# A change to a kernel

A Trainium2 kernel in raw Bass. Each change is traced through the code before it is run; then its result is given, and at the end why.

## The inputs

From the reference program:

~~~python
D_MODEL = 1024
BATCH = 1
SEQ = 512
DEPTH = 2
DEC_BATCH = 1
DEC_SEQ = 512
PAST_LEN = 128
N_MIXERS = 2
N_A_LAYERS = (DEPTH + 1) // 2
N_B_LAYERS = DEPTH // 2
HEAD_DIM = 64
DILATION_PAIRS = ((128, 1), (512, 4), (2048, 16))
N_GROUPS_A = len(DILATION_PAIRS)
HEADS_PER_GROUP = 4
N_HEADS_A = N_GROUPS_A * HEADS_PER_GROUP
ATTN_WIDTH = N_HEADS_A * HEAD_DIM
CHUNK = 128
GATE_WIDTH = D_MODEL
N_SPATIAL_GROUPS = 8
SPATIAL_GROUP_WIDTH = GATE_WIDTH // N_SPATIAL_GROUPS
D_FF = 2816
CONV_WIDTH = 3
EPS = 1e-6
NEG_INF = -1e30
kernel_name = 'hybrid_dilated_attn_chunk_gmlp_encoder'
_drawn_inputs = setup_inputs
def setup_inputs(seed: int = 0) -> dict:
    key = jax.random.key(seed)
    ks = jax.random.split(key, 18)
    f32 = jnp.float32
    def nrm(k, shape, scale):
        return jax.random.normal(k, shape, f32) * scale
    def gain(k, shape):
        return 1.0 + 0.02 * jax.random.normal(k, shape, f32)
    return {
        'x_prompt': nrm(ks[0], (BATCH, SEQ, D_MODEL), 1.0),
        'x_sample': nrm(ks[1], (DEC_BATCH, DEC_SEQ, D_MODEL), 1.0),
        'attn_norm_g': gain(ks[2], (N_A_LAYERS, D_MODEL)),
        'attn_w_qkv': nrm(ks[3], (N_A_LAYERS, D_MODEL, 3 * ATTN_WIDTH), D_MODEL ** -0.5),
        'attn_q_norm_g': gain(ks[4], (N_A_LAYERS, HEAD_DIM)),
        'attn_k_norm_g': gain(ks[5], (N_A_LAYERS, HEAD_DIM)),
        'attn_w_o': nrm(ks[6], (N_A_LAYERS, ATTN_WIDTH, D_MODEL), ATTN_WIDTH ** -0.5),
        'gmlp_norm_g': gain(ks[7], (N_B_LAYERS, D_MODEL)),
        'gmlp_w_in': nrm(ks[8], (N_B_LAYERS, D_MODEL, 2 * GATE_WIDTH), D_MODEL ** -0.5),
        'gmlp_v_norm_g': gain(ks[9], (N_B_LAYERS, GATE_WIDTH)),
        'gmlp_w_spatial': nrm(ks[10], (N_B_LAYERS, N_SPATIAL_GROUPS, CHUNK, CHUNK), CHUNK ** -0.5),
        'gmlp_b_spatial': gain(ks[11], (N_B_LAYERS, N_SPATIAL_GROUPS, CHUNK)),
        'gmlp_w_out': nrm(ks[12], (N_B_LAYERS, GATE_WIDTH, D_MODEL), GATE_WIDTH ** -0.5),
        'ffn_norm_g': gain(ks[13], (DEPTH, D_MODEL)),
        'ffn_w_up': nrm(ks[14], (DEPTH, D_MODEL, 2 * D_FF), D_MODEL ** -0.5),
        'ffn_conv_w': nrm(ks[15], (DEPTH, CONV_WIDTH, 2 * D_FF), CONV_WIDTH ** -0.5),
        'ffn_conv_b': nrm(ks[16], (DEPTH, 2 * D_FF), 0.02),
        'ffn_w_down': nrm(ks[17], (DEPTH, D_FF, D_MODEL), D_FF ** -0.5),
    }
def setup_inputs(seed=0):
    import zlib
    import numpy as np
    out = dict(_drawn_inputs(seed))
    spreads = {}
    factors = {'attn_norm_g': 8.0,
     'attn_q_norm_g': 8.0,
     'attn_k_norm_g': 8.0,
     'gmlp_norm_g': 3.43,
     'gmlp_v_norm_g': 24.827,
     'gmlp_b_spatial': 24.855,
     'ffn_conv_b': 11.968,
     'ffn_norm_g': 8.0}
    for name, (base, spread) in spreads.items():
        noise = np.random.default_rng([zlib.crc32(name.encode()), seed]).standard_normal(out[name].shape)
        drawn = base * np.exp(spread * noise) if base else spread * noise
        out[name] = __import__('jax').numpy.asarray(drawn.astype(out[name].dtype))
    for name, factor in factors.items():
        out[name] = (out[name] * factor).astype(out[name].dtype)
    return out
~~~

## The kernel

This version passes the check below. Parts that the changes do not touch are left out, as marked.

~~~python
from contextlib import ExitStack
import concourse.bass as bass
from concourse import mybir
F32 = mybir.dt.float32
F32R = mybir.dt.float32r
ACT = mybir.ActivationFunctionType
ALU = mybir.AluOpType
AX_X = mybir.AxisListType.X
ds = bass.ds
P = 128
D = 1024
S = 512
KD = D // P
NS = 2
HD = 64
AW = 768
KO = AW // P
R = 4
FF = 2816
FT = FF // P
NLAYER = 2
EPS = 1e-6
QK_TILES = 2 * KO
# ... lines 24 to 26 left out
SLOPES = [2.0 ** (-8.0 * (h + 1) / 12) for h in range(12)]
KEYS = S + 2 * P
NUNIT = NS * 4 * R
# ... lines 30 to 49 left out
POS = {jq: n for n, jq in enumerate(ORDER)}
# ... lines 51 to 64 left out
def build(nc, xT, w_qkv, w_o, w_in, w_out, w_up, w_down, wsT, bs, vec, dist, squares, yT):
    with ExitStack() as ctx:
        def sem(name):
            return ctx.enter_context(nc.semaphore(name))
# ... lines 69 to 79 left out
        NV = vec.shape[1]
        v_sb, at = place("vectors", [P, NV], F32, at)
# ... lines 82 to 85 left out
        smax, at = place("score_max", [P, 3, 4], F32, at)
# ... lines 87 to 120 left out
        dist_sb, _ = place("dist_sb", [P, 9, P], F32, dist_at)
        owh, at = place("owh", [P, 2, KO, P], F32R, w_at)
        owl, at = place("owl", [P, 2, KO, P], F32R, at)
        ows, at = place("ows", [P, 2, KO, P], F32, at)
        tail1 = act1_at + KO * NS * S * 4
        z_sb, _ = place("z", [P, 2, KEYS], F32, tail1)
        z2_sb = rstd[:].rearrange("p s n -> p (s n)")[:, 0:KEYS]
        z_first = [place(f"z_first{q}", [P, KEYS], F32, w_at + 8 * q * KB)[0] for q in range(2)]
        xsum, _ = place("xsum", [P, 2, S], F32, tail1)
        pT, _ = place("pT", [P, 2, KEYS], F32, tail1 + KD * NS * S * 4)
        ffn_mem = []
        for layer, u_at, d_at in ((0, act2_at, act1_at), (1, act1_at, act2_at)):
# ... lines 133 to 136 left out
            spl = [place(f"spl{n}{q}", [P, 2, HALFK, P], F32R, r_at + a * KB)[0] for q, a in enumerate(spl_at)]
# ... lines 138 to 174 left out
        bank = ctx.enter_context(nc.psum_tensor("bank", [P, 8, S], F32))
        bank_flat = bank[:].rearrange("p b n -> p (b n)")
        G_ATTN, G_GMLP, G_FFN, G_V, G_QK = 0, 8, 16, 32, 40
        CW, CB = 52, 52 + NLAYER * 3 * 2 * FT
        def col(c):
            return v_sb[:, ds(c, 1)]
# ... lines 181 to 217 left out
        b_t = sem("b_t")
        b_hi = sem("b_hi")
        b_lo = sem("b_lo")
        cp_t1 = sem("cp_t1")
        cp_u2 = sem("cp_u2")
        cp_p5 = sem("cp_p5")
        c_add = sem("c_add")
        h_st = [sem(f"h_st{s}") for s in range(NS)]
        d_ld = [sem(f"d_ld{q}") for q in range(4)]
        d_hi = sem("d_hi")
        d_lo = sem("d_lo")
        d_used = sem("d_used")
        d_mm = sem("d_mm")
        x_add = sem("x_add")
        x_out = sem("x_out")
        x_back = sem("x_back")
        xg_hi = sem("xg_hi")
        xg_lo = sem("xg_lo")
        x_nat = sem("x_nat")
        sq_done = sem("sq_done")
        sq_add = sem("sq_add")
        v_stat = sem("v_stat")
        v_root = sem("v_root")
        v_rec = sem("v_rec")
        v_dg = sem("v_dg")
        v_row = sem("v_row")
        table_ld = sem("table_ld")
        st_sqrt = sem("st_sqrt")
        heads_set = sem("heads_set")
        qn_raw = sem("qn_raw")
        qn_high = sem("qn_high")
        qn_sq = sem("qn_sq")
        qn_sqrt = sem("qn_sqrt")
        qn_rec = sem("qn_rec")
# ... lines 252 to 259 stand in the diff
        t_mm = sem("t_mm")
        t_ev = sem("t_ev")
        pv_mm = sem("pv_mm")
        o_hi = sem("o_hi")
        o_lo = sem("o_lo")
        cv_mid = sem("cv_mid")
        cv_left = sem("cv_left")
        cv_done = sem("cv_done")
        silu = sem("silu")
        hid = sem("hid")
        u_gelu = sem("u_gelu")
        vv_ss = sem("vv_ss")
        vv_sum = sem("vv_sum")
        vv_sqrt = sem("vv_sqrt")
        vv_rec = sem("vv_rec")
        vv_done = sem("vv_done")
        y_f = sem("y_f")
        y_hi = sem("y_hi")
        y_lo = sem("y_lo")
        stored = sem("stored")
        block = ctx.enter_context(nc.Block())
        def u_group(t):
            return UP_U + (4 * t - 2 if t else 0)
        def gate_group(t):
            return UP_U + (4 * t + 4 if t < KD - 1 else 4 * KD - 2)
        def wout_group(r):
            return (r % 2, r // 2) if r < 4 else (r // 2, r % 2)
        def z_buf(n):
            if n < 2:
                return z_first[n][:]
            return z_sb[:, n % 3] if n % 3 < 2 else z2_sb
        def banks(j):
            z = j % 2
            return 5 * z, 5 * z + 1, 5 * z + 2, 3 + z
        def raw_landed(layer, j):
# ... lines 295 to 300 left out
        def _(sp):
# ... lines 302 to 313 left out
            def with_v_slab(sl):
# ... lines 315 to 319 left out
                if sl == 3:
                    for i, m in enumerate((ident, heads1, ones)):
# ... lines 322 to 325 left out
            def qk_load(t):
                for h in range(2):
                    to = (h if t % 3 == 0 else 1 - h) * HD
                    c = t * P + h * HD
                    sp.dma_start(qws[:, t % 2, :, to:to + HD], w_qk[:, :, c:c + HD]).then_inc(qk_ld[t % 2], 16)
# ... lines 331 to 335 left out
            sp.dma_start(dist_sb[:], dist).then_inc(dist_ld, 16)
# ... lines 337 to 367 left out
                for s in range(NS):
                    sp.wait_ge(h_st[s], 16 * (layer * NUP + k + 1))
                m = ffn_mem[layer]["tile"][n % 4]
                sp.dma_start(m["hw"][:], hidden[layer, k]).then_inc(d_ld[n % 4], 16)
                sp.dma_start(m["ww"][:], w_down[layer, k * P:(k + 1) * P, w * S:(w + 1) * S]) \
                    .then_inc(d_ld[n % 4], 16)
            def ffn_loads(layer):
                raw_load(layer, 0)
                for m in range(KD):
                    if layer == 0:
                        sp.wait_ge(x_nat, 2 * m + 2)
                    else:
                        sp.wait_ge(dn_ev, BANKS + DN_WOUT + (4 if m < 2 else 2 * m + 2))
                    sp.dma_start(x_kept[layer, m], x[:, m].rearrange("p s n -> p (s n)")).then_inc(x_out, 16)
                    if m == 0 and layer == 0:
                        sp.wait_ge(pv_mm, NUNIT)
                        raw_load(layer, 1)
                if layer == 1:
                    sp.wait_ge(dn_mm, DN_WOUT + KD * NS)
                    raw_load(layer, 1)
                for j in range(NUP):
                    if j == NUP - 1:
                        tile_load(layer, 0)
                        tile_load(layer, 1)
                    if j:
                        store(layer, j - 1)
                    if j + 2 < NUP:
                        raw_load(layer, j + 2)
                    if j == PLAIN + 2:
                        sp.wait_ge(b_lo, NB * (layer + 1))
                        for m in range(KD):
                            sp.dma_start(x[:, m].rearrange("p s n -> p (s n)"), x_kept[layer, m]).then_inc(x_back, 16)
                tile_load(layer, 2)
                tile_load(layer, 3)
# ... lines 402 to 408 stand in the diff
                    return
                tile_used(sp, 0, NTILE - 1)
                for q in range(2):
                    sp.dma_start(u_first_ld[q][:], w_in_v[:, :, q * P:(q + 1) * P]).then_inc(wt_ld[q], 16)
                sp.dma_start(ws_sb[:], wsT).then_inc(gml_ld, 16)
                sp.dma_start(bs_sb[:], bs).then_inc(gml_ld, 16)
            sp.wait_ge(sp_lo, NENT)
            slabs(gws, w_in_v, D, GH, NSLAB_V, (0, 0, 1, 1), with_gv_slab)
            sp.wait_ge(vs_split, NSLAB_V + NSLAB)
            for t in range(2, 2 * KD):
                sp.wait_ge(wt_split, WT_U + t - 1)
                w, c = (w_in_v, t) if t < KD else (w_out_v, t - KD)
                sp.dma_start(mws[:, t % 2], w[:, :, c * P:(c + 1) * P]).then_inc(wt_ld[t % 2], 16)
            sp.wait_ge(wt_split, WT_WOUT + KD)
            ffn_loads(1)
            for i, (m, s) in enumerate(GROUPS):
                sp.wait_ge(x_add, len(GROUPS) + i + 1)
                sp.dma_start(yT[m, :, s], x[:, m, s]).then_inc(stored, 16)
            sp.wait_ge(stored, 16 * KD * NS)
        @block.tensor
        def _(pe):
            mm = nc.tensor.matmul
            def passes(out, wh, wl, ah, al, first, last):
                mm(out, wh, ah, start=first, stop=False)
                mm(out, wh, al, start=False, stop=False)
                return mm(out, wl, ah, start=False, stop=last)
            def up_group(n, b, wh, wl, act, s, kn=KD, ring=None):
                pe.wait_ge(up_ev, n + 1)
                for k in range(kn):
                    last = passes(bank[:, b], wh[:, k], wl[:, k], act[0][:, k, s], act[1][:, k, s],
                                  k == 0, k == kn - 1)
                last.then_inc(up_mm, 1)
            def stats(n, s, adds, cols):
                pe.wait_ge(sq_add, adds)
# ... lines 443 to 501 left out
            def gv_tokens(step):
                for p in range(NPASS):
                    s = p % 2
                    for k in range(KD):
                        sl = KD * p + k
                        pe.wait_ge(vs_split, NSLAB_V + sl + 1)
                        for c in range(NT):
# ... lines 509 to 511 left out
                            if k == 0:
# ... lines 513 to 518 left out
                                elif p == 1:
                                    pe.wait_ge(dn_ev, BANKS + DN_WOUT)
                            o = bank[:, b]
                            xh, xl = actQ[0][:, k, s, c * P:(c + 1) * P], actQ[1][:, k, s, c * P:(c + 1) * P]
                            mm(o, xh, gwh[:, sl % 4], start=(k == 0), stop=False)
                            mm(o, xh, gwl[:, sl % 4], start=False, stop=False)
                            last = mm(o, xl, gwh[:, sl % 4], start=False, stop=(k == KD - 1))
                            if k == KD - 1:
                                last.then_inc(v_mm, 1)
                        if k < KD - 1:
                            last.then_inc(vs_used, 1)
                        if p == 0:
                            step(k)
            for b in range(BANKS):
                pe.wait_ge(up_ev, b + 1)
                pe.wait_ge(dn_ev, b + 1)
            v_tokens()
            pe.wait_ge(heads_set, 1)
            pe.wait_ge(v_ev, NPASS * NT - NT)
            for r in range(4):
                qk_group(0, 0, r)
                if r == 1:
                    pe.wait_ge(v_ev, NPASS * NT)
                if r:
                    qk_norm(0, r - 1)
            with pe.Fori(1, QK_TILES // 2 - 1) as j:
                for r in range(4):
                    qk_group(j * 4, j * 2, r)
                    qk_norm(j * 4, r - 1)
            for r in range(2):
                qk_group(QK_TILES * NS - 4, QK_TILES - 2, r)
                qk_norm(QK_TILES * NS - 4, r - 1)
            units = [(s, j, rho) for s in range(NS) for j in range(4) for rho in range(R)]
            def scores(n):
                s, j, rho = units[n]
                if n == 0:
                    pe.wait_ge(up_ev, UP_U + 2)
                    pe.wait_ge(dn_ev, BANKS + DN_QKN + QK_TILES)
# ... lines 557 to 563 stand in the diff
                    qs = qk[rows, g + KO * (j // 2), s, mine]
                    k_tile = KO // 2 + g + KO * (j // 2)
                    if g == 0:
                        mm(bank[:, 0, :], qs, qk[rows, k_tile, s, :], start=True, stop=True)
                    else:
                        last = mm(bank[:, 1, (g - 1) * P:g * P], qs, qk[rows, k_tile, s, mine],
                                  start=True, stop=True)
                last.then_inc(s_mm, 1)
            def turn(n):
                pe.wait_ge(z_done, n + 1)
                if n == 0:
                    pe.wait_ge(up_ev, BANKS + UP_U)
                if n >= 1:
                    pe.wait_ge(t_ev, n)
                for b in range(KEYS // P):
                    last = nc.tensor.transpose(bank_flat[:, 2 * S + b * P:2 * S + (b + 1) * P],
                                               z_buf(n)[:, b * P:(b + 1) * P], ident[:])
                last.then_inc(t_mm, 1)
            def values(n):
                s, j, rho = units[n]
                pair = (n // R) % 2
                pe.wait_ge(t_ev, n + 1)
                if n == 0:
                    pe.wait_ge(dn_ev, BANKS + DN_WO - 2)
                if n == R:
                    pe.wait_ge(qn_sqrt, QK_TILES * NS)
                if rho == 0 and n >= 2 * R:
                    pe.wait_ge(o_lo, 2 * (n // R) - 2)
                pt = pT[:, n % 2]
                mine = slice(rho * P, (rho + 1) * P)
                b0, b1 = 4 + 2 * pair, 5 + 2 * pair
                rows = slice(HD * (j % 2), HD * (j % 2) + HD)
                def near(c):
                    return mm(bank[0:HD, b0, mine], vt[:, s, c, j * HD:(j + 1) * HD], pt[:, c * P:(c + 1) * P],
                              start=(c == 0), stop=(c == NT - 1), skip_group_check=True)
                def far(g):
                    h = 4 * g + j
                    out = bank[HD:P, b0, mine] if g == 1 else bank[rows, b1, mine]
                    return mm(out, vt[:, s, rho, h * HD:(h + 1) * HD],
                              pt[:, S + (g - 1) * P:S + g * P], start=True, stop=True, skip_group_check=True)
                near(0)
                far(1)
                near(1)
                far(2)
                near(2)
                near(3).then_inc(pv_mm, 1)
            def wo_group(j, r, ks=range(KO)):
# ... lines 611 to 614 left out
                for k in ks:
                    last = passes(bank[:, 4 + (DN_WO + r) % 4], owh[:, q, k], owl[:, q, k],
                                  act1h[:, k, s], act1l[:, k, s], k == 0, k == KO - 1)
                if ks[-1] == KO - 1:
                    last.then_inc(dn_mm, 1)
            for n in range(NUNIT + 3):
                if n < NUNIT:
# ... lines 622 to 628 left out
                if 0 <= n - 2 < NUNIT:
# ... lines 630 to 634 left out
                if n == NUNIT:
                    pe.wait_ge(o_lo, 2 * (2 * 4 - 1))
                    wo_group(0, 0, range(2))
            wo_group(0, 0, range(2, KO))
# ... lines 639 to 801 left out
        def _(act):
# ... lines 803 to 805 left out
            def ring_hi(tile, stage, wh, used=None, q=None):
                q = tile % 2 if q is None else q
# ... lines 808 to 811 left out
                if used is not None:
                    act.wait_ge(used[0], used[1])
                A(wh[:, q], stage[:, q], ACT.Copy).then_inc(wt_hi, 1)
            act.dma_start(v_sb[:], vec).then_inc(const_ld, 16)
            act.wait_ge(eps_set, 1)
            A(rstd_col[:, 0, 0:1], eps[:, 0:1], ACT.Copy).then_inc(table_ld, 1)
            act.wait_ge(const_ld, 16)
            def slab_hi(sl, stage, wh, n0):
                act.wait_ge(vs_ld[sl % 4], 16 * ((n0 + sl) // 4 + 1))
                slab_wait(act, sl, n0)
                A(wh[:, sl % 4], stage[:, sl % 4], ACT.Copy).then_inc(vs_hi, 1)
            def x_hi(k):
                if k == 0:
                    act.wait_ge(x_first_ld, 16)
                    A(act1h[:, 0, 0], x[:, 0, 0], ACT.Copy, scale=col(G_ATTN)).then_inc(x_first_hi, 1)
                    act.wait_ge(x_ld[0], 16)
                    A(act1h[:, 0, 1], x[:, 0, 1], ACT.Copy, scale=col(G_ATTN)).then_inc(xg_hi, 1)
                else:
                    act.wait_ge(x_ld[k], 16)
                    A(act1h[:, k], x[:, k], ACT.Copy, scale=col(G_ATTN + k)).then_inc(xg_hi, 1)
            for k, sl in V_ORDER:
                if sl is not None:
                    slab_hi(sl, vws, vwh, 0)
                if k is not None:
# ... lines 836 to 841 left out
            A(rstd_col[:].rearrange("p s c -> p (s c)"), bank[:, NS * NT - 1, VH:VH + NS * NT], ACT.Sqrt,
              scale=1.0 / D, bias=eps[:, 0:1]).then_inc(v_root, 1)
            def root(n, width):
                act.wait_ge(dn_mm, n + 1)
                b = bank[:, 4 + n % 4, 0:width]
                A(b, b, ACT.Sqrt, scale=1.0 / D, bias=eps[:, 0:1]).then_inc(st_sqrt, 1)
            def v_out(h, b):
# ... lines 849 to 852 left out
                A(vt[:, s, c, h * VH:(h + 1) * VH], bank[:, b, 0:VH], ACT.Copy, scale=rstd_col[:, s, c:c + 1]) \
                    .then_inc(v_ev, 1)
                if h == 0:
                    A(rstd[:, s, c * P:(c + 1) * P], bank[:, b, VH:S], ACT.Copy).then_inc(v_row, 1)
            def token_ev(p, dst, width, func):
                half, s = p // 2, p % 2
                for c in range(NT):
                    act.wait_ge(v_mm, NS * 2 * NT + p * NT + c + 1)
                    A(dst[:, s, c, half * width:(half + 1) * width], bank[:, 4 * s + c, 0:width], func,
                      scale=rstd_col[:, s, c:c + 1]).then_inc(v_ev, 1)
            for sl in range(KD, NSLAB_V):
                if sl == KD + 4:
                    for q in range(2):
                        ring_hi(q, qws, qwh)
                slab_hi(sl, vws, vwh, 0)
                if sl == KD + 2:
                    for b in range(NS * NT):
                        v_out(0, b)
            for b in range(NS * NT):
                v_out(1, b)
            def qk_step(n0, r, split, sqrt):
                if sqrt:
                    qk_sqrt(n0 + (r - 1), (r - 1) % 4)
                act.wait_ge(up_ev, n0 + (BANKS + r + 1))
                A(sq[:], sumsq[:, r % 2], ACT.Square).then_inc(qn_raw, 1)
                act.wait_ge(qn_raw, n0 + (r + 1))
                A(sq_high[:], sq[:], ACT.Copy).then_inc(qn_high, 1)
                if split and r % 2 == 1:
                    q = r // 2
                    act.wait_ge(qk_ld[q], n0 * 8 + 64)
                    act.wait_ge(up_mm, n0 + (r + 1))
                    A(qwh[:, q], qws[:, q], ACT.Copy).then_inc(wt_hi, 1)
            def qk_sqrt(n, r):
                act.wait_ge(dn_mm, n + (DN_QKN + 1))
                b = bank[:, 4 + (DN_QKN + r) % 4]
                A(b, b, ACT.Sqrt, scale=1.0 / HD, bias=eps[:, 0:1]).then_inc(qn_sqrt, 1)
            act.wait_ge(mat_ld, 16 * 3)
            A(heads1_r[:], heads1[:], ACT.Copy).then_inc(heads_set, 1)
            for r in range(4):
                qk_step(0, r, True, r > 0)
            with act.Fori(1, QK_TILES // 2 - 1) as j:
                for r in range(4):
# ... lines 895 to 904 stand in the diff
                act.wait_ge(qn_raw, QK_TILES * NS - 1 + g)
# ... lines 906 to 913 stand in the diff
                        act.wait_ge(pv_mm, u - 1)
                    A(pT[:, u % 2], bank_flat[:, 2 * S:2 * S + KEYS], ACT.Copy).then_inc(t_ev, 1)
# ... lines 916 to 927 stand in the diff
                    late_square(0)
                if n == 3:
                    act.wait_ge(dn_mm, QK_TILES * NS)
                    for g in range(2):
                        A(late_roots[g][:], bank[:, 6 + g], ACT.Sqrt, scale=1.0 / HD, bias=eps[:, 0:1]) \
                            .then_inc(qn_sqrt, 1)
                if n in (8, 9):
                    if n == 8:
                        act.wait_ge(up_mm, UP_U)
                    ring_hi(WT_WO + n - 8, ows, owh)
                u = n - 3
                if u >= 0 and u % R == R - 1:
                    s, j = u // (4 * R), (u // R) % 4
                    pair = (u // R) % 2
                    rows = slice(HD * (j % 2), HD * (j % 2) + HD)
                    act.wait_ge(pv_mm, u + 1)
                    A(act1h[:, j, s], bank[:, 4 + 2 * pair], ACT.Copy).then_inc(o_hi, 1)
                    A(act1h[rows, 4 + j // 2, s], bank[rows, 5 + 2 * pair], ACT.Copy).then_inc(o_hi, 1)
            def wo_body(j, split):
                for q in range(2):
                    for s in range(NS):
                        r = 2 * q + s
                        resid_x(j * 4 + (DN_WO + r), j * 2 + q, s, actQ, G_FFN, j * 4 + (8 + r),
                                j * 4 + (SQ_1 + r), s)
                    if split:
                        act.wait_ge(wt_ld[q], j * 16 + 32)
                        act.wait_ge(dn_mm, j * 4 + (DN_WO + 2 * q + 2))
                        A(owh[:, q], ows[:, q], ACT.Copy).then_inc(wt_hi, 1)
            def resid_x(n, m, s, dst, gain, xg_n, sq_n, perm):
                added = value(n + (BANKS + 1))
                act.wait_ge(const_ld, 16)
                act.wait_ge(dn_ev, added)
                A(xv(m, s, True), xsum[:, perm].rearrange("p (r i) -> p r i", r=R), ACT.Copy).then_inc(x_nat, 1)
                back = value(xg_n + (1 - 8))
                act.wait_ge(const_ld, 16)
                act.wait_ge(x_nat, back)
                resid_n(m, s, dst, gain, sq_n)
# ... lines 965 to 967 left out
            def resid_hi(m, s, dst, gain):
                A(dst[0][:, ds(m, 1), s].rearrange("p o n -> p (o n)"), xv(m, s), ACT.Copy,
                  scale=col(m + gain)).then_inc(xg_hi, 1)
# ... lines 971 to 975 left out
            def resid_n(m, s, dst, gain, sq_n):
                resid_hi(m, s, dst, gain)
# ... lines 978 to 980 left out
            def ffn(layer):
# ... lines 982 to 984 left out
                def hi(n):
                    j, o = ORDER[n]
                    kind = o if j < PLAIN else WEIGHT[o]
                    if kind >= S1:
                        act.wait_ge(w_sum, 4 * (v0 + j - PLAIN) + kind - S1 + 1)
                        src = mem["sums"][:, kind - S1]
                    else:
                        act.wait_ge(raw_ld[j % 2], raw_landed(layer, j))
                        src = mem["raw"][j % 2][:, kind]
                    if n >= RING:
                        act.wait_ge(prod, w0 + n - RING + 1)
                    elif n >= 2:
                        act.wait_ge(dn_mm, (DN_WOUT if layer else DN_WO) + KD * NS)
                    A(mem["spl"][n % RING][:, 0], src, ACT.Copy).then_inc(sp_hi, 1)
                def done(j, o):
                    act.wait_ge(prod, w0 + POS[j, o] + 1)
                def copy_t1(j):
# ... lines 1002 to 1004 left out
                    A(t1, bank[:, banks(j)[0]], ACT.Copy).then_inc(cp_t1, 1)
                def copy_u2(j):
                    done(j, P6)
                    act.wait_ge(c_add, adds_before(layer, j))
                    A(u2, bank[:, banks(j)[0]], ACT.Copy).then_inc(cp_u2, 1)
                def copy_p5(j):
# ... lines 1011 to 1013 left out
                    A(sumsq[:, j % 2], bank[:, banks(j)[2]], ACT.Copy).then_inc(cp_p5, 1)
                def mid(j, q):
# ... lines 1016 to 1020 left out
                    elif q < 3:
# ... lines 1022 to 1027 left out
                    A(dst, bank[:, (b, d, c, a)[q]], ACT.Identity, scale=col(tap),
                      bias=col(CB + layer * 2 * FT + tile)).then_inc(cv_mid, 1)
# ... lines 1030 to 1032 left out
                def part(o, src):
                    A(bh[o][:], src, ACT.Copy).then_inc(b_hi, 1)
# ... lines 1035 to 1037 left out
                def first_jobs():
# ... lines 1039 to 1042 left out
                    A(rstd_col[:].rearrange("p s c -> p (s c)"), bank[:, 6, 0:NS * NT], ACT.Sqrt, scale=1.0 / D,
                      bias=eps[:, 0:1]).then_inc(st_root, 1)
                    act.wait_ge(x_out, 16 * KD * (layer + 1))
                    act.wait_ge(xg_lo, KD + 32 * layer + 16)
                    for k in range(HALFK):
                        A(x[:, k, 1], x[:, k, 1], ACT.Copy, scale=col(G_FFN + layer * KD + k)).then_inc(b_gain, 1)
                    hi(5)
                    for s in range(NS):
                        act.wait_ge(st_row, layer * NS + s + 1)
                        A(rstd[:, s], bank[:, 5 - s], ACT.Copy).then_inc(st_copy, 1)
                    for k in range(KD):
                        act.wait_ge(b_norm, layer * 12 + k + 1)
                        A(bh[(P1, P2)[k // HALFK]][:, k % HALFK], x[:, k, 0], ACT.Copy).then_inc(b_hi, 1)
# ... lines 1056 to 1129 left out
                def tile_hi(n):
                    m = mem["tile"][n % 4]
                    act.wait_ge(d_ld[n % 4], 32 * (layer * NTILE // 4 + n // 4 + 1))
                    A(m["hh"][:], m["hw"][:], ACT.Copy).then_inc(d_hi, 1)
                    A(m["wh"][:], m["ww"][:], ACT.Copy).then_inc(d_hi, 1)
# ... lines 1135 to 1170 left out
            def v_norm(s):
# ... lines 1172 to 1179 left out
                A(vrs[:, s], vrs[:, s], ACT.Sqrt, scale=1.0 / D, bias=eps[:, 0:1]).then_inc(vv_sqrt, 1)
            for sl in range(4, NSLAB):
# ... lines 1182 to 1189 left out
                if sl in (24, 25):
                    q = sl % 2
                    act.wait_ge(wt_ld[q], 16 * ((WT_U - QK_TILES) // 2) + 16)
                    A(u_first[q][:, 0], u_first_ld[q][:], ACT.Copy).then_inc(wt_hi, 1)
# ... lines 1194 to 1207 left out
            for s in range(NS):
                for k in range(KD):
# ... lines 1210 to 1213 left out
                    A(act2h[:, k, s], u_sb[:, k, s], ACT.Copy).then_inc(y_hi, 1)
# ... lines 1215 to 1226 left out
        def _(dve):
# ... lines 1228 to 1232 left out
            def ring_lo(tile, stage, wh, wl):
                q = tile % 2
                dve.wait_ge(wt_hi, tile + 1)
                lo(wl[:, q], stage[:, q], wh[:, q]).then_inc(wt_split, 1)
            for i in range(BANKS):
                V.memset(smax[:, 0, i:i + 1], 0.0).then_inc(up_ev, 1)
            for i in range(BANKS):
                V.memset(smax[:, 1, i:i + 1], 0.0).then_inc(dn_ev, 1)
            V.memset(eps[:], EPS).then_inc(eps_set, 1)
            dve.wait_ge(const_ld, 16)
            def xg(out, xt, g, high):
                return V.scalar_tensor_tensor(out=out, in0=xt, scalar=g, in1=f(high), op0=ALU.mult,
                                              op1=ALU.subtract)
            def slab_lo(sl, stage, wh, wl, n0):
                dve.wait_ge(vs_hi, n0 + sl + 1)
                lo(wl[:, sl % 4], stage[:, sl % 4], wh[:, sl % 4]).then_inc(vs_split, 1)
            def input_square(k):
                dve.wait_ge(sq_done, k + 1)
                if k == 0:
                    V.tensor_copy(sumsq[:], xsq[:, 0]).then_inc(sq_add, 1)
                else:
                    dve.wait_ge(sq_add, k)
                    V.tensor_tensor(sumsq[:], sumsq[:], xsq[:, k % 4], ALU.add).then_inc(sq_add, 1)
            def x_lo(k):
                if k == 0:
                    dve.wait_ge(x_first_hi, 1)
                    xg(act1l[:, 0, 0], x[:, 0, 0], col(G_ATTN), act1h[:, 0, 0]).then_inc(x_first_lo, 1)
                    dve.wait_ge(xg_hi, 1)
                    xg(act1l[:, 0, 1], x[:, 0, 1], col(G_ATTN), act1h[:, 0, 1]).then_inc(xg_lo, 1)
                else:
                    dve.wait_ge(xg_hi, k + 1)
                    xg(act1l[:, k], x[:, k], col(G_ATTN + k), act1h[:, k]).then_inc(xg_lo, 1)
            for k, sl in V_ORDER:
                if sl is not None:
# ... lines 1267 to 1272 stand in the diff
                    input_square(KD - 1)
            def inverse(n, out, nst):
                dve.wait_ge(st_sqrt, nst + 1)
                width = out.shape[-1]
                V.reciprocal(out, bank[:, 4 + n % 4, 0:width]).then_inc(dn_ev, 1)
            dve.wait_ge(v_root, 1)
            V.reciprocal(rstd_col[:], rstd_col[:]).then_inc(v_rec, 1)
            dve.wait_ge(v_rec, 1)
            dve.wait_ge(mat_ld, 16 * 3)
            for s in range(NS):
                V.tensor_tensor(v_diag[:, s], ident[:].unsqueeze(1).to_broadcast([P, NT, P]),
                                rstd_col[:, s].unsqueeze(2).to_broadcast([P, NT, P]), ALU.mult).then_inc(v_dg, 1)
            for sl in range(KD, NSLAB_V):
                slab_lo(sl, vws, vwh, vwl, 0)
                if sl == KD + 5:
                    for q in range(2):
                        ring_lo(q, qws, qwh, qwl)
            def qk_norm(n, r, m):
                s = r % 2
                dve.wait_ge(qn_sqrt, n + 1)
                b = bank[:, 4 + (DN_QKN + r) % 4]
                V.reciprocal(b, b).then_inc(qn_rec, 1)
                dve.wait_ge(qn_rec, n + 1)
                V.scalar_tensor_tensor(out=qk[:, ds(m, 1), s].rearrange("p o n -> p (o n)"), in0=sumsq[:, s],
                                       scalar=col(m + G_QK), in1=b, op0=ALU.mult, op1=ALU.mult) \
                    .then_inc(dn_ev, 1)
            def qk_step(n0, m0, r, split, norm):
                dve.wait_ge(up_mm, n0 + (r + 1))
                s = r % 2
                if not (isinstance(n0, int) and n0 + r < 2):
                    dve.wait_ge(dn_ev, n0 + (BANKS + DN_QKN + r - 1))
                V.tensor_tensor(sumsq[:, s], bank[:, r], rstd[:, s], ALU.mult).then_inc(up_ev, 1)
                if norm:
                    qk_norm(n0 + (r - 1), (r - 1) % 4, m0 + (r - 1) // 2)
                if split and r % 2 == 1:
                    q = r // 2
# ... lines 1309 to 1314 stand in the diff
                for r in range(4):
                    qk_step(j * 4, j * 2, r, True, True)
# ... lines 1317 to 1325 stand in the diff
                if n == 2:
                    dve.wait_ge(up_ev, BANKS + UP_U)
                if n == 3:
                    dve.wait_ge(up_mm, UP_U)
# ... lines 1330 to 1349 stand in the diff
                    unit(n)
                if n == NUNIT:
                    norm(n - 1)
                if n in (9, 10):
                    ring_lo(WT_WO + n - 9, ows, owh, owl)
                if n == 1:
                    qk_norm(QK_TILES * NS - 3, 1, QK_TILES - 2)
                if n < 2:
                    r = QK_TILES * NS - 2 + n
                    dve.wait_ge(up_mm, r + 1)
                    dve.wait_ge(dn_ev, BANKS + DN_QKN + r - 1)
                    V.tensor_tensor(sumsq[:, n], bank[:, 2 + n], rstd[:, n], ALU.mult).then_inc(up_ev, 1)
                if n in LATE_HALF:
                    g, h = LATE_HALF[n]
                    half = slice(h * S // 2, (h + 1) * S // 2)
                    dve.wait_ge(qn_sqrt, QK_TILES * NS - 1 + g)
                    V.reciprocal(late_roots[g][:, half], late_roots[g][:, half]).then_inc(qn_half, 1)
                    if h:
                        dve.wait_ge(qn_half, 2 * g + 2)
                        V.scalar_tensor_tensor(out=qk[:, QK_TILES - 1, g], in0=sumsq[:, g],
                                               scalar=col(G_QK + QK_TILES - 1), in1=late_roots[g][:],
                                               op0=ALU.mult, op1=ALU.mult).then_inc(dn_ev, 1)
                u = n - 4
                if u >= 0 and u % R == R - 1:
                    s, j = u // (4 * R), (u // R) % 4
                    pair = (u // R) % 2
                    rows = slice(HD * (j % 2), HD * (j % 2) + HD)
                    dve.wait_ge(o_hi, 2 * (u // R) + 2)
                    lo(act1l[:, j, s], bank[:, 4 + 2 * pair], act1h[:, j, s]).then_inc(o_lo, 1)
                    lo(act1l[rows, 4 + j // 2, s], bank[rows, 5 + 2 * pair], act1h[rows, 4 + j // 2, s]) \
                        .then_inc(o_lo, 1)
            def tile(t, m, s):
                return t[:, ds(m, 1), s].rearrange("p o n -> p (o n)")
            def resid_lo(m, s, dst, gain, xg_n):
                dve.wait_ge(xg_hi, xg_n + 1)
                xg(tile(dst[1], m, s), tile(x, m, s), col(m + gain), tile(dst[0], m, s)).then_inc(xg_lo, 1)
            def wo_body(j, split):
                for r in range(4):
# ... lines 1388 to 1394 left out
                    V.tensor_tensor(xsum[:, s], bank[:, 4 + (DN_WO + r) % 4], tile(x, j * 2 + q, s), ALU.add) \
# ... lines 1396 to 1402 left out
            dve.wait_ge(t_mm, NUNIT)
            with dve.Fori(0, KD // 2 - 1) as j:
                wo_body(j, True)
            def ffn(layer):
# ... lines 1407 to 1409 left out
                def w_lo(n):
                    j, o = ORDER[n]
                    kind = o if j < PLAIN else WEIGHT[o]
                    src = mem["sums"][:, kind - S1] if kind >= S1 else mem["raw"][j % 2][:, kind]
                    dve.wait_ge(sp_hi, w0 + n + 1)
                    lo(mem["spl"][n % RING][:, 1], src, mem["spl"][n % RING][:, 0]).then_inc(sp_lo, 1)
                def norm(k, s, r):
                    V.scalar_tensor_tensor(out=x[:, k, s], in0=x[:, k, s], scalar=col(G_FFN + layer * KD + k), in1=r,
                                           op0=ALU.mult, op1=ALU.mult).then_inc(b_norm, 1)
                def part(o, src, n):
                    dve.wait_ge(b_hi, layer * NB + n)
                    lo(bl[o][:], src, bh[o][:]).then_inc(b_lo, 1)
# ... lines 1422 to 1427 left out
                def scaled(j, half):
                    a, b, c, d = banks(j)
                    done(j, (A12, A22)[half])
                    for s, e in enumerate(((b, c), (d, a))[half]):
                        V.tensor_tensor(bank[:, e], bank[:, e], rstd[:, s ^ half], ALU.mult).then_inc(c_add, 1)
                def c11(j):
# ... lines 1434 to 1436 left out
                    V.tensor_tensor(bank[:, b], bank[:, b], t1, ALU.add).then_inc(c_add, 1)
                def c22(j):
# ... lines 1439 to 1441 left out
                    V.tensor_tensor(bank[:, d], bank[:, a], sumsq[:, j % 2], ALU.add).then_inc(c_add, 1)
                def c12(j):
# ... lines 1444 to 1446 left out
                    V.tensor_tensor(bank[:, c], bank[:, c], u2, ALU.add).then_inc(c_add, 1)
                def taps(j, q):
# ... lines 1449 to 1451 left out
                    src = bank[:, (b, d, c, a)[q]]
                    dst = (yg[:, 0], hb[:, 1], yg[:, 1], hb[:, 0])[q]
                    dve.wait_ge(cv_mid, n + 1)
                    V.scalar_tensor_tensor(out=dst[:, 1:S], in0=src[:, 0:S - 1], scalar=col(tap),
                                           in1=dst[:, 1:S], op0=ALU.mult, op1=ALU.add).then_inc(cv_left, 1)
                    dve.wait_ge(cv_left, n + 1)
                    V.scalar_tensor_tensor(out=dst[:, 0:S - 1], in0=src[:, 1:S], scalar=col(tap + 4 * FT),
                                           in1=dst[:, 0:S - 1], op0=ALU.mult, op1=ALU.add).then_inc(cv_done, 1)
                def gated_hidden(j, s):
                    dve.wait_ge(silu, (u0 + j) * 2 + s + 1)
                    dve.wait_ge(cv_done, (u0 + j) * 4 + (2 if s else 4))
                    V.tensor_tensor(hb[:, s], bank[:, banks(j)[1 + s]], hb[:, s], ALU.mult).then_inc(hid, 1)
# ... lines 1464 to 1466 left out
                def first_jobs():
# ... lines 1468 to 1473 left out
                    for s in range(NS):
                        V.tensor_tensor(mem["dg"][:, s], ident[:].unsqueeze(1).to_broadcast([P, NT, P]),
                                        rstd_col[:, s].unsqueeze(2).to_broadcast([P, NT, P]), ALU.mult) \
# ... lines 1477 to 1570 left out
                def evict(i):
# ... lines 1572 to 1575 left out
                    V.tensor_tensor(x[:, m, s], bank[:, i % 8], x[:, m, s], ALU.add).then_inc(x_add, 1)
# ... lines 1577 to 1622 left out
            def v_norm(s):
                dve.wait_ge(vv_ss, 8 * (s + 1))
                V.tensor_tensor(vrs[:, s], vss[:, s, :, 0], vss[:, s, :, 1], ALU.add).then_inc(vv_sum, 1)
# ... lines 1626 to 1628 left out
                for c in range(NT):
                    V.tensor_scalar(gv_sb[:, s, c], gv_sb[:, s, c], vrs[:, s, c:c + 1], None, ALU.mult) \
# ... lines 1631 to 1633 left out
            def u_evict(t):
                for s in range(NS):
                    n = u_group(t) + s
                    dve.wait_ge(up_mm, n + 1)
                    V.tensor_tensor(u_sb[:, t, s], bank[:, n % 4], rstd[:, s], ALU.mult).then_inc(up_ev, 1)
                if t < KD - 1:
                    ring_lo(WT_U + t + 2, mws, mwh, mwl)
            def gated(t, s):
# ... lines 1642 to 1646 left out
                V.scalar_tensor_tensor(out=st, in0=bank[:, n % 4].rearrange("p (c n) -> p c n", c=NT),
                                       scalar=col(G_V + t),
                                       in1=bs_sb[:, t:t + 1].to_broadcast([P, NT, P]),
                                       op0=ALU.mult, op1=ALU.add).then_inc(up_ev, 1)
                dve.wait_ge(up_ev, BANKS + n + 1)
                dve.wait_ge(u_gelu, 2 * t + s + 1)
                V.tensor_tensor(u_sb[:, t, s], u_sb[:, t, s], sumsq[:, s], ALU.mult).then_inc(y_f, 1)
# ... lines 1654 to 1679 left out
            for r in range(KD * NS):
# ... lines 1681 to 1685 left out
                V.tensor_tensor(x[:, m, s], bank[:, 4 + n % 4], x[:, m, s], ALU.add).then_inc(dn_ev, 1)
# ... lines 1687 to 1695 left out
        def _(pool):
            G = nc.gpsimd
            def add(n, m, s, square):
# ... lines 1699 to 1701 left out
                else:
                    pool.wait_ge(sq_add, n)
                    G.tensor_tensor(sumsq[:, s], sumsq[:, s], square, ALU.add).then_inc(sq_add, 1)
            def by_tile(n0, first=1):
                with pool.Fori(first, KD) as m:
                    for s in range(NS):
                        add(m * NS + (n0 + s), 1, s, sq[:])
# ... lines 1709 to 1711 left out
            def ffn(layer):
                mem = ffn_mem[layer]
                w0, v0 = layer * NENT, layer * NWIN
                def s_sum(j, kind, after):
                    out = mem["sums"][:, kind - S1]
                    a, b, op = {S1: (A21, A22, ALU.add), S2: (S1, A11, ALU.subtract), S3: (A11, A21, ALU.subtract),
# ... lines 1718 to 1721 left out
                    if after is not None:
# ... lines 1723 to 1728 left out
                G.tensor_tensor(x[:, 0:HALFK, 1], x[:, 0:HALFK, 1], rstd[:, 1:2].to_broadcast([P, HALFK, S]),
                                ALU.mult).then_inc(b_norm12, 1)
# ... lines 1731 to 1745 left out
            for s in range(NS):
                add(SQ_1 + s, 0, s, sq[:])
            by_tile(SQ_1)
            ffn(0)
            for i, (m, s) in enumerate(GROUPS):
                add(SQ_2 + i, m, s, squares2[:, i % 2])
            for r in range(4):
                add(SQ_3 + r, *wout_group(r), sq[:])
            by_tile(SQ_3, 2)
            ffn(1)
def kernel(x_prompt, x_sample, attn_norm_g, attn_w_qkv, attn_q_norm_g, attn_k_norm_g, attn_w_o,
# ... lines 1757 to 1769 left out
    vec = c(np.concatenate(
        [cols(attn_norm_g), cols(gmlp_norm_g), cols(ffn_norm_g), cols(gmlp_v_norm_g)]
        + ([gq] * (KO // 2) + [gk] * (KO // 2)) * 2 + [cols(ffn_conv_w), cols(ffn_conv_b)], axis=1))
    wo = np.asarray(attn_w_o)[0].reshape(3, 4, HD, D)
    wo = c(np.concatenate([wo[:2].transpose(1, 0, 2, 3).reshape(8 * HD, D), wo[2].reshape(4 * HD, D)]))
# ... lines 1775 to 1780 left out
    far = 1e33
    blocks = []
    for d in range(3, -4, -1):
        t = np.abs(4 * (i - k) + d)
        blocks.append(np.where(t <= 64, t, far))
    t = np.abs(i - k)
    blocks.append(np.where(t <= 64, 4 * t, far))
    blocks.append(np.where(t % 4 == 0, 4 * t, far))
    dist = c(np.stack(blocks, axis=1).astype(np.float32))
    squares = c(np.stack([np.eye(P), np.kron(np.eye(2), np.ones((HD, HD))), np.ones((P, P))])
# ... lines 1791 to 1802 left out
~~~

## The check

Each version is built for the chip and then run in the instruction-level simulator with its race detector on. The run must end, and the outputs must be finite and agree with the reference within bounds. A version can fail by a data race, a semaphore race, a deadlock, NaN or inf, wrong values, a read of memory that it has not written, or a refusal by the build. The simulator fills memory that was never written with NaN and refuses most reads of bytes that still belong to an earlier tile.

## Change 1, to the kernel above

~~~diff
--- before.py
+++ after.py
@@ -252,8 +252,8 @@
         qn_half = sem("qn_half")
         s_mm = sem("s_mm")
         z_seg = sem("z_seg")
-        z_max = sem("z_max")
-        z_nmax = sem("z_nmax")
+        q_scaled = sem("q_scaled")
+        dist_scaled = sem("dist_scaled")
         z_exp = sem("z_exp")
         z_rec = sem("z_rec")
         z_done = sem("z_done")
@@ -402,7 +402,7 @@
                 store(layer, NUP - 1)
                 for n in range(4, NTILE):
                     tile_load(layer, n)
-            sp.wait_ge(z_seg, 3 * NUNIT)
+            sp.wait_ge(z_seg, 2 * NUNIT)
             ffn_loads(0)
             def with_gv_slab(sl):
                 if sl != 7:
@@ -557,7 +557,7 @@
                 if n in (2 * R, 6 * R):
                     pe.wait_ge(dn_ev, BANKS + DN_WO - (1 if n == 2 * R else 0))
                 if n >= 1:
-                    pe.wait_ge(z_seg, 3 * n)
+                    pe.wait_ge(z_seg, 2 * n)
                 mine = slice(rho * P, (rho + 1) * P)
                 for g in range(3):
                     rows = slice(HD, P) if (j % 2) ^ (g > 0) else slice(0, HD)
@@ -895,10 +895,6 @@
                     qk_step(j * 4, r, True, True)
             for r in range(2):
                 qk_step(QK_TILES * NS - 4, r, False, True)
-            def normed(n):
-                act.wait_ge(z_rec, n + 1)
-                z = z_buf(n)
-                A(z, z, ACT.Copy, scale=smax[:, n % 3, 3:4]).then_inc(z_done, 1)
             def late_square(g):
                 act.wait_ge(up_ev, BANKS + UP_U - 1 + g)
                 A(sq[:], sumsq[:, g], ACT.Square).then_inc(qn_raw, 1)
@@ -906,8 +902,6 @@
                 A(sq_high[:], sq[:], ACT.Copy).then_inc(qn_high, 1)
             for n in range(NUNIT + 3):
                 u = n - 2
-                if n == 2:
-                    normed(n - 1)
                 if 0 <= u < NUNIT:
                     act.wait_ge(t_mm, u + 1)
                     if u >= 2:
@@ -916,12 +910,10 @@
                 if n == 2:
                     act.wait_ge(dn_mm, QK_TILES * NS - 1)
                     late_square(1)
-                elif 1 <= n <= NUNIT:
-                    normed(n - 1)
                 if n < NUNIT:
-                    act.wait_ge(z_nmax, n + 1)
+                    act.wait_ge(z_seg, 2 * n + 2)
                     z = z_buf(n)
-                    A(z, z, ACT.Exp, scale=HD ** -0.5, bias=smax[:, n % 3, 1:2],
+                    A(z, z, ACT.Exp, scale=-1.0, bias=smax[:, n % 3, 1:2],
                       accum_out=smax[:, n % 3, 2:3]).then_inc(z_exp, 1)
                 if n == 0:
                     qk_sqrt(QK_TILES * NS - 3, 1)
@@ -1267,6 +1259,15 @@
                     slab_lo(sl, vws, vwh, vwl, 0)
                 if k is not None:
                     x_lo(k)
+                if k == KD - 1:
+                    for m in range(KO):
+                        tile, far = m % 3 + KO * (m // 3), m % 3 > 0
+                        for h in range(2):
+                            rows, j = slice(h * HD, (h + 1) * HD), 2 * (m // 3) + (1 - h if far else h)
+                            gain = v_sb[rows, G_QK + tile:G_QK + tile + 1]
+                            V.tensor_scalar(gain, gain, -(HD ** -0.5) / SLOPES[j], None, ALU.mult) \
+                                .then_inc(q_scaled, 1)
+                if k is not None:
                     if k:
                         input_square(k - 1)
                 elif sl == KD - 2:
@@ -1309,6 +1310,7 @@
                     dve.wait_ge(wt_hi, m0 + (q + 3))
                     lo(qwl[:, q], qws[:, q], qwh[:, q]).then_inc(wt_split, 1)
             dve.wait_ge(v_row, NS * NT)
+            dve.wait_ge(q_scaled, KO * 2)
             for r in range(4):
                 qk_step(0, 0, r, True, r > 0)
             with dve.Fori(1, QK_TILES // 2 - 1) as j:
@@ -1317,9 +1319,16 @@
             for r in range(2):
                 qk_step(QK_TILES * NS - 4, QK_TILES - 2, r, False, True)
             dve.wait_ge(dist_ld, 16)
+            for g in (1, 2):
+                V.tensor_scalar(dist_sb[:, 6 + g], dist_sb[:, 6 + g], SLOPES[4 * g] / SLOPES[0], None, ALU.mult) \
+                    .then_inc(dist_scaled, 1)
+            dve.wait_ge(dist_scaled, 2)
             def norm(n):
+                z = z_buf(n)
                 dve.wait_ge(z_exp, n + 1)
                 V.reciprocal(smax[:, n % 3, 3:4], smax[:, n % 3, 2:3]).then_inc(z_rec, 1)
+                dve.wait_ge(z_rec, n + 1)
+                V.tensor_scalar(z, z, smax[:, n % 3, 3:4], None, ALU.mult).then_inc(z_done, 1)
             def unit(n):
                 s, j, rho = n // (4 * R), (n // R) % 4, n % R
                 dve.wait_ge(s_mm, n + 1)
@@ -1330,20 +1339,15 @@
                 if n >= 3:
                     dve.wait_ge(t_mm, n - 2)
                 z = z_buf(n)
-                for g, (lo_, hi_, blk) in enumerate(((0, 4, 3 - rho), (4, 5, 7), (5, 6, 8))):
-                    c = slice(lo_ * P, hi_ * P)
-                    src = bank_flat[:, c]
-                    V.scalar_tensor_tensor(out=z[:, c], in0=dist_sb[:, blk:blk + hi_ - lo_]
-                                           .rearrange("p b n -> p (b n)"),
-                                           scalar=-(HD ** 0.5) * SLOPES[4 * g + j], in1=src, op0=ALU.mult,
-                                           op1=ALU.add).then_inc(z_seg, 1)
+                V.tensor_tensor_reduce(z[:, 0:S], bank_flat[:, 0:S],
+                                       dist_sb[:, 3 - rho:7 - rho].rearrange("p b n -> p (b n)"), SLOPES[j], 3.0e38,
+                                       ALU.add, ALU.min, smax[:, n % 3, 0:1]).then_inc(z_seg, 1)
+                dve.wait_ge(z_seg, 2 * n + 1)
+                V.tensor_tensor_reduce(z[:, S:KEYS], bank_flat[:, S:KEYS],
+                                       dist_sb[:, 7:9].rearrange("p b n -> p (b n)"), SLOPES[j],
+                                       smax[:, n % 3, 0:1], ALU.add, ALU.min, smax[:, n % 3, 1:2]).then_inc(z_seg, 1)
                 if n:
                     norm(n - 1)
-                dve.wait_ge(z_seg, 3 * n + 3)
-                V.tensor_reduce(smax[:, n % 3, 0:1], z, AX_X, ALU.max).then_inc(z_max, 1)
-                dve.wait_ge(z_max, n + 1)
-                V.tensor_scalar(smax[:, n % 3, 1:2], smax[:, n % 3, 0:1], -(HD ** -0.5), None, ALU.mult) \
-                    .then_inc(z_nmax, 1)
             LATE_HALF = {5: (0, 0), 6: (0, 1), 9: (1, 0), 13: (1, 1)}
             for n in range(NUNIT + 4):
                 if n < NUNIT:
~~~

### Trace

1. Hunks in diff order.
 - Semaphores: `z_max`, `z_nmax` become `q_scaled`, `dist_scaled`.
 - SP: `z_seg` 3*NUNIT becomes 2*NUNIT, before `ffn_loads(0)`.
 - PE `scores`: `z_seg` 3n becomes 2n, guarding banks 0 and 1.
 - ACT: `normed` and its two calls go; exp waits `z_seg` 2n+2, scale -1.0.
 - DVE prologue: twelve `tensor_scalar` on `v_sb` columns G_QK+tile, and the nested `if` is re-split.
 - DVE: wait `q_scaled` 12 before the first `qk_step`.
 - DVE: `dist_sb` blocks 7 and 8 scaled in place; `norm` also multiplies z and increments `z_done`.
 - DVE `unit`: three segments, a max and a negation become two `tensor_tensor_reduce`.

2. Are the right gain columns scaled? `tile = m % 3 + KO * (m // 3)` for m=0..5 gives 0,1,2,6,7,8. `([gq] * (KO // 2) + [gk] * (KO // 2)) * 2` puts gq at exactly those tiles and gk at 3,4,5,9,10,11. The scores read `qk[rows, g + KO * (j // 2), s, mine]`, with rows upper when `(j % 2) ^ (g > 0)`. For g=0, half h belongs to j%2=h; for g>0, to 1-h. The diff has `2 * (m // 3) + (1 - h if far else h)`, which matches. `qk_load` swaps halves for `t % 3` nonzero, also matching.

3. Is the algebra the same? Before: exp(HD^-0.5·qk − SLOPES[4g+j]·dist). Taking the five arguments as scale, start value, add, min and accumulator, z = SLOPES[j]·(−HD^-0.5·qk/SLOPES[j] + d'). For g=0, d' is dist. For g=1,2, d' is dist·SLOPES[4g]/SLOPES[0]; times SLOPES[j] that is 2^(-8(4g+j+1)/12) = SLOPES[4g+j]. Then exp(−z + min z) has the same exponent, at most 0. The Trainium skill does not give this instruction's argument order; the code's use is coherent with this reading.

4. Ranges: far 1e33 times 0.63 stays finite, exp of −6e32 is 0, and 3.0e38 is below the fp32 maximum. The second reduction starts from `smax[:, n % 3, 0:1]`, so slot 1 covers all 768 keys. The self-distance 0 keeps the minimum finite, and the exp sum is at least 1. Extra rounding is one fp32 multiply on a gain.

5. Gain ordering. `dve.wait_ge(const_ld, 16)` stands before the V_ORDER loop, so `v_sb` is loaded. Each half-column is written once, 6·2=12 increments, and `dve.wait_ge(q_scaled, KO * 2)` precedes every `qk_norm`. Do other engines read those bytes concurrently? ACT reads `col(G_ATTN + k)`, 0..7, and later other gains; G_QK is 40..51 and CW begins at 52. Partitions 0..63 and 64..127 are start partitions 0 and 64. The bytes are disjoint.

6. Control split: the original `if k is not None` held x_lo, then `if k: input_square(k-1)`, with an `elif sl == KD - 2`. The new second `if k is not None` retains that pairing. Names `tile`, `rows`, `j`, `gain` are loop locals; `def tile(t, m, s)` comes later and rebinds before its use in `resid_lo`. `lo` is not rebound.

7. Dist scaling: `dist_ld` 16 is waited, two increments, then `dist_scaled` 2. Indices 7 and 8 are precisely the blocks used by `dist_sb[:, 7:9]`; `3 - rho:7 - rho` spans at most 0..6, so the near blocks stay unscaled. Shapes are 512 and 256. One input is PSUM and one SBUF, within the skill's limit of one PSUM tensor input for VectorE.

8. Counts of `z_seg`: unit 0 raises it to 1, 2; unit 1 to 3, 4; unit 31 to 63, 64. The second reduce of unit n waits 2n+1, covering the same-engine read of slot 0, which the skill says the DRAIN does not protect. ACT waits 2n+2. PE scores(n) waits 2n, both reads of unit n-1, so banks 0 and 1 are not rewritten under DVE. SP waits 64, when dist is finished. Left-out lines cannot be checked for other uses of these names.

9. The removed `normed` carried the wait `z_rec` n+1 on ACT. What leaned on it? Slot 2 is written by exp n and was read by reciprocal n-3. DVE now waits `z_rec` itself in norm(n-3), run within unit n-2, long before unit n's `z_seg` that ACT waits on. Slot 1 rewritten by unit n was read as bias by exp n-3; norm(n-3) waited `z_exp` n-2. Slot 3 is read by z's multiply; unit n waits `t_mm` n-2, which follows `z_done` n-2. All are ordered.

10. The z buffer: DVE writes, ACT exps after `z_seg`, DVE multiplies after `z_exp` n+1, PE transposes after `z_done` n+1. Unit n≥3 waits `t_mm` n-2, so buffer reuse by thirds is safe. n=2 uses rstd, after `up_ev` BANKS+UP_U. The `z_first` buffers share `w_at` with owh/owl: `ring_hi` at n=8 comes after ACT waited `t_mm` 7, and `ring_lo` at n=9 after DVE waited 7. At the tail `dve.wait_ge(t_mm, NUNIT)` precedes xsum.

11. Could the engines lock? Start: unit 0, exp 0. DVE n=1: unit 1, then norm 0 waits `z_exp` 1, available. PE turn(0) needs `z_done` 1 and `up_ev` BANKS+UP_U, completed by DVE's n=1 work. ACT at n=2 waits `t_mm` 1, no longer preceded by the wait for `z_rec` 2, so it is looser. Middle n=10: unit 10 waits `t_mm` 8, i.e. turn(7), whose `z_done` 8 came in unit 8's pass. End: `if n == NUNIT: norm(n - 1)` gives `z_done` 32. turn(n) needs scores(n+1) issued first, as before, because reciprocal n also sat in unit n+1. No cycle shows.

12. Weighing: no fault was found in counts, buffers or arithmetic. The riskiest new access is the accumulator slot 0 read by the second reduction, closed by `dve.wait_ge(z_seg, 2 * n + 1)`. What remains is the builder's treatment of `tensor_tensor_reduce` with a pointer start value, which no printed line contradicts. The forecast is a pass.

Verdict before the run: it passes the check (chance of passing: 80 in 100).

### Result

The version passed the check. It also gave the right result on a Trainium2 chip.

## Why change 1 passed

A near version deadlocked:

~~~text
DeadlockException: Deadlock detected!
simulate(): machine quiescent with 12 timeline(s) still parked — deadlock:
  The program has branches, so an instruction said to be still to come may never run.
  Core 0: SP is stuck at I-308 (DMACopy, kernel.py:350): z_seg (Sem190) is 64 and must be >= 96. Everything found on this core that adds to it has run; DVE I-18374 (ISA, kernel.py:1346) is the last in program order.
  Core 0: DVE is stuck at I-14833 (TensorTensor, kernel.py:1224): sp_hi (Sem138) is 0 and must be >= 1. ACT I-11455 (Activation, kernel.py:990) would add 1, but ACT is stuck at it; 289 more instructions would add to it.
[cut]
~~~

From that version to this one:

~~~diff
--- before.py
+++ after.py
@@ -403,5 +403,5 @@
                 for n in range(4, NTILE):
                     tile_load(layer, n)
-            sp.wait_ge(z_seg, 3 * NUNIT)
+            sp.wait_ge(z_seg, 2 * NUNIT)
             ffn_loads(0)
             def with_gv_slab(sl):
~~~

The rewrite changes how often `z_seg` is raised: each `unit` now issues two `tensor_tensor_reduce`, each with `.then_inc(z_seg, 1)`, where three segments stood before. `NUNIT = NS * 4 * R` is 32, so the final value falls from 96 to 64. Every printed absolute wait on it must fit the new count: PE has `2 * n`, ACT `2 * n + 2`, DVE `2 * n + 1`, and SP `sp.wait_ge(z_seg, 2 * NUNIT)` before `ffn_loads(0)`. The SP line is the easiest to forget, because it lies far from the attention code.

The near version differs in that line alone and keeps `3 * NUNIT`. Its message says SP is stuck with `z_seg` 64 "and must be >= 96", and that everything found on that core that adds to it has run. So `ffn_loads(0)` never starts. DVE I-14833 waits for `sp_hi`, which ACT I-11455 would raise. Likely ACT waits there on `raw_ld`, for loads that SP never issues; the message does not show ACT's wait.

The rule, from the code and the message: a wait above the sum of all increments never ends. The value 64 is also the last increment, so the SP wait still comes after every read of `dist_sb` by a `unit`.

The trace in hindsight. The forecast was right. Step 8 decided it: it recounted 2, 4 and 64 and matched them against the PE, ACT and SP waits, including the SP line where the near version fails. One sentence is false: step 4 calls one multiply on a gain the extra rounding, but blocks 7 and 8 of `dist_sb` are also multiplied by a ratio that is not a power of two, and the sum is scaled by `SLOPES[j]`; the passing check shows that the values stay within bounds. Step 8 says itself that other uses of the names in left-out lines could not be checked. Step 11 leans on PE loop lines that are not printed for where `turn` is called. Steps 3 and 12 left open the argument order of `tensor_tensor_reduce` and its pointer start value; the passing check and the right result on the chip settle that both work here.

To carry over. When a rewrite changes how many increments one loop trip gives a semaphore, recompute the final total and every absolute wait on it, on each engine, including waits far from the edited loop.
